# A change to a kernel

A Trainium2 kernel in raw Bass. Each change is traced through the code before it is run; then its result is given, and at the end why.

## The inputs

From the reference program:

~~~python
D_MODEL = 1024
BATCH = 1
SEQ = 2048
DEPTH = 1
HEAD_DIM = 64
MIX_WIDTH = D_MODEL
RWKV_WIDTH = MIX_WIDTH // 2
ATTN_WIDTH = MIX_WIDTH - RWKV_WIDTH
RWKV_HEADS = RWKV_WIDTH // HEAD_DIM
ATTN_Q_HEADS = ATTN_WIDTH // HEAD_DIM
ATTN_KV_HEADS = 2
ATTN_GROUP = ATTN_Q_HEADS // ATTN_KV_HEADS
DECAY_LORA = 64
ICLR_LORA = 64
GATE_LORA = 128
N_DIRS = 2
WINDOW = 128
BLOCK = 128
REL_BUCKETS = 32
REL_MAX_DIST = 128
D_FF = ((8 * D_MODEL // 3 + 127) // 128) * 128
CONV_WIDTH = 3
NORM_EPS = 1e-6
LNX_EPS = 64e-5
RWKV_SPLITS = [RWKV_WIDTH, 2 * RWKV_WIDTH, 3 * RWKV_WIDTH,
               3 * RWKV_WIDTH + DECAY_LORA, 3 * RWKV_WIDTH + DECAY_LORA + ICLR_LORA]
RWKV_COLS = 3 * RWKV_WIDTH + DECAY_LORA + ICLR_LORA + GATE_LORA
KV_COLS = ATTN_KV_HEADS * HEAD_DIM
ATTN_COLS = ATTN_WIDTH + 2 * KV_COLS
N_IN = RWKV_COLS + ATTN_COLS
kernel_name = "hybrid_rwkv7_swa_convglu_encoder"
_drawn_inputs = setup_inputs
def setup_inputs(seed: int = 0) -> dict:
    key = jax.random.key(seed)
    ks = jax.random.split(key, 26)
    L, C = DEPTH, RWKV_WIDTH
    nrm = lambda k, shape, s: jax.random.normal(k, shape, jnp.float32) * s
    return {
        "x": nrm(ks[0], (BATCH, SEQ, D_MODEL), 1.0),
        "g_mix": 1.0 + nrm(ks[1], (L, D_MODEL), 0.02),
        "w_in": nrm(ks[2], (L, D_MODEL, N_IN), D_MODEL ** -0.5),
        "mu_prev": jax.random.uniform(ks[3], (L, RWKV_COLS), jnp.float32, 0.0, 0.5),
        "mu_next": jax.random.uniform(ks[4], (L, RWKV_COLS), jnp.float32, 0.0, 0.5),
        "w0": jax.random.uniform(ks[5], (L, N_DIRS, C), jnp.float32, -6.5, -1.0),
        "w2": nrm(ks[6], (L, N_DIRS, DECAY_LORA, C), 0.1),
        "a0": nrm(ks[7], (L, N_DIRS, C), 0.3),
        "a2": nrm(ks[8], (L, N_DIRS, ICLR_LORA, C), 0.5 * ICLR_LORA ** -0.5),
        "g2": nrm(ks[9], (L, GATE_LORA, C), GATE_LORA ** -0.5),
        "k_k": 0.85 + nrm(ks[10], (L, C), 0.05),
        "k_a": 1.0 + nrm(ks[11], (L, C), 0.05),
        "r_k": nrm(ks[12], (L, RWKV_HEADS, HEAD_DIM), 0.1),
        "lnx_w": 1.0 + nrm(ks[13], (L, C), 0.02),
        "lnx_b": nrm(ks[14], (L, C), 0.01),
        "q_gain": 1.0 + nrm(ks[15], (L, HEAD_DIM), 0.02),
        "k_gain": 1.0 + nrm(ks[16], (L, HEAD_DIM), 0.02),
        "rel_bias": nrm(ks[17], (REL_BUCKETS, ATTN_Q_HEADS), 0.3),
        "sink": nrm(ks[18], (L, ATTN_Q_HEADS), 0.5),
        "w_out": nrm(ks[19], (L, MIX_WIDTH, D_MODEL), MIX_WIDTH ** -0.5),
        "g_ffn": 1.0 + nrm(ks[20], (L, D_MODEL), 0.02),
        "w_up": nrm(ks[21], (L, D_MODEL, 2 * D_FF), D_MODEL ** -0.5),
        "conv_w": nrm(ks[22], (L, CONV_WIDTH, 2 * D_FF), CONV_WIDTH ** -0.5),
        "conv_b": nrm(ks[23], (L, 2 * D_FF), 0.01),
        "w_down": nrm(ks[24], (L, D_FF, D_MODEL), D_FF ** -0.5),
    }
def setup_inputs(seed=0):
    import zlib
    import numpy as np
    out = dict(_drawn_inputs(seed))
    spreads = {}
    factors = {'g_mix': 3.504,
     'w2': 4.276,
     'lnx_w': 28.062,
     'lnx_b': 60.821,
     'q_gain': 8.0,
     'k_gain': 8.0,
     'rel_bias': 7.87,
     'sink': 8.0,
     'g_ffn': 12.647,
     'conv_b': 24.917}
    for name, (base, spread) in spreads.items():
        noise = np.random.default_rng([zlib.crc32(name.encode()), seed]).standard_normal(out[name].shape)
        drawn = base * np.exp(spread * noise) if base else spread * noise
        out[name] = __import__('jax').numpy.asarray(drawn.astype(out[name].dtype))
    for name, factor in factors.items():
        out[name] = (out[name] * factor).astype(out[name].dtype)
    return out
~~~

## The kernel

This version passes the check below. Parts that the changes do not touch are left out, as marked.

~~~python
from contextlib import ExitStack
import numpy as np
import concourse.bass as bass
from concourse import mybir
ALU = mybir.AluOpType
ACT = mybir.ActivationFunctionType
AX_X = mybir.AxisListType.X
F32 = mybir.dt.float32
F32R = mybir.dt.float32r
P = 128
T = 2048
DM = 1024
KD = DM // P
NT = 512
TN = T // NT
HD = 64
RW = 512
RU = RW // P
R_TILES = 14
AH = 8
L = 64
# ... lines 22 to 24 left out
EPS = 1e-6
LNX_EPS = 64e-5
KAPPA = float(np.exp(-0.5))
# ... lines 28 to 58 left out
def semaphores(nc, ctx, phase, names):
    return {n: ctx.enter_context(nc.semaphore(f"{phase}_{n}")) for n in names}
# ... lines 61 to 64 left out
    pe.matmul(out, w_hi, x_hi, start=start, stop=False)
    pe.matmul(out, w_hi, x_lo, start=False, stop=False)
    return pe.matmul(out, w_lo, x_hi, start=False, stop=stop)
STEP = 16
BIAS_COPIES = STEP + P // STEP - 1
def first_block(nc, K):
# ... lines 71 to 75 left out
    with ExitStack() as ctx:
        sb = lambda n, s, t=F32: ctx.enter_context(nc.sbuf_tensor("first_" + n, s, t))
        ps = lambda n, s: ctx.enter_context(nc.psum_tensor("first_" + n, s, F32))
        S = semaphores(nc, ctx, "first", [
            "const_in", "rb_in", "ones_set", "bias_row", "bias_copied", "bias_out", "gained"]
            + [f"x_in{k}" for k in range(KD)] + ["q_saved0", "q_saved1"]
            + ["x_squared", "x_summed", "x_rooted", "x_inverted", "scaled", "high", "low",
               "w_in0", "w_in1", "w_hi", "w_lo", "projected", "copied", "squared", "summed", "rooted", "inverted", "normed",
               "turned", "v_copied"])
# ... lines 85 to 101 left out
        early = K.v_tok.rearrange("p b t -> p (b t)")
        onehot, outside, row = early[0:32, 0:512], early[0:1, 512:1024], early[0:AH, 1024:1536]
        toks = lambda n: slice(n * NT, (n + 1) * NT)
        is_qk = lambda g: g >= 0 and g % MT < QK
        qk_count = lambda g: g // MT * QK + min(g % MT, QK)
        def done(eng, name, n):
            if n > 0:
                eng.wait_ge(S[name], n)
# ... lines 110 to 112 left out
        with nc.Block() as block:
            @block.sync
            def _(sp):
                def load_x(n, ks):
                    for k in ks:
                        done(sp, "low", (n - 1) * KD + k + 1)
                        sp.dma_start(xt[:, k], K.d["xT"][:, k, toks(n)]).then_inc(S[f"x_in{k}"], 16)
# ... lines 120 to 133 left out
                def body(g, n, m):
# ... lines 135 to 138 left out
                    if m >= 1 and is_qk(g - 1) and m - 1 < QK - 1:
                        q = g - 1
                        done(sp, "normed", qk_count(q) + 1)
                        sp.dma_start(K.q_dram[:, m - 1, toks(n)], raw[:, q % 2]).then_inc(
# ... lines 143 to 193 left out
            def _(act):
# ... lines 195 to 199 left out
                def root(n):
                    done(act, "x_summed", (n + 1) * KD)
                    done(act, "scaled", n * KD)
                    nc.scalar.activation(inv[:, :], p_ss[:, :], ACT.Sqrt, scale=1.0 / DM,
                                         bias=K.vec("eps")).then_inc(S["x_rooted"], 1)
                def high(n, ks):
                    for k in ks:
                        done(act, "scaled", n * KD + k + 1)
                        nc.scalar.activation(K.h_hi[:, k, toks(n)], xt[:, k], ACT.Copy,
                                             scale=K.vec("g_mix", k)).then_inc(S["high"], 1)
# ... lines 210 to 213 left out
                def head_root(g):
# ... lines 215 to 217 left out
                    nc.scalar.activation(head_inv[:, g % 2], p_heads[:, g % 2], ACT.Sqrt, scale=1.0 / HD,
                                         bias=K.vec("eps")).then_inc(S["rooted"], 1)
# ... lines 220 to 261 left out
            def _(pool):
                tt = nc.gpsimd.tensor_tensor
                def scale(n, ks):
                    for k in ks:
                        done(pool, "x_inverted", n + 1)
                        tt(xt[:, k], xt[:, k], inv[:, :], ALU.mult).then_inc(S["scaled"], 1)
                def split(g):
                    done(pool, "w_hi", g + 1)
                    tt(w_lo[:, g % 2], w[:, g % 2], w_hi[:, g % 2].bitcast(F32), ALU.subtract).then_inc(
# ... lines 271 to 280 left out
            def _(dve):
# ... lines 282 to 284 left out
                def low(n, ks):
                    for k in ks:
                        done(dve, "high", n * KD + k + 1)
                        nc.vector.scalar_tensor_tensor(
                            out=K.h_lo[:, k, toks(n)], in0=xt[:, k], scalar=K.vec("g_mix", k),
                            in1=K.h_hi[:, k, toks(n)].bitcast(F32), op0=ALU.mult,
                            op1=ALU.subtract).then_inc(S["low"], 1)
# ... lines 292 to 303 left out
                nc.vector.tensor_scalar(q_gain[:, :], K.vec("q_gain"), -HD ** -0.5, None, ALU.mult).then_inc(
# ... lines 305 to 322 left out
def attention_block(nc, K):
# ... lines 324 to 329 left out
    with ExitStack() as ctx:
        sb = lambda n, s: ctx.enter_context(nc.sbuf_tensor("attention_" + n, s, F32))
        ps = lambda n, s: ctx.enter_context(nc.psum_tensor("attention_" + n, s, F32))
        S = semaphores(nc, ctx, "attention", [
            "bias_in", "q_in0", "q_in1", "q_zeroed", "sink_set", "end_sink", "scored", "biased", "exped", "inverted",
            "scaled_pool", "scaled_dve", "turned", "copied_even", "copied_odd", "weighed", "out_copied",
            "out_saved0", "out_saved1"])
# ... lines 337 to 351 left out
        def done(eng, name, n):
            if n > 0:
                eng.wait_ge(S[name], n)
# ... lines 355 to 368 left out
        with nc.Block() as block:
# ... lines 370 to 397 left out
            def _(pe):
                def score(i, b, h):
                    lo, hi = window(b)
# ... lines 401 to 406 left out
                def turn(i, b, h):
                    lo, hi = window(b)
# ... lines 409 to 414 left out
                def weigh(i, b, h):
                    lo, hi = window(b)
# ... lines 417 to 427 left out
            def copy_turned(eng, copy, i, b, name):
                lo, hi = window(b)
                done(eng, "turned", i + 1)
                done(eng, "weighed", i // HH - 1)
                copy(prob_t[:, i // HH % 2, lo // P:hi // P, i % HH],
                     p_t[:, i % 3, lo:hi].rearrange("p (c q) -> p c q", q=P)).then_inc(S[name], 1)
            def scale_rows(eng, ops, i, b, h, name):
                lo, hi = window(b)
# ... lines 436 to 439 left out
            def _(act):
                done(act, "sink_set", 1)
                def exp(i, b, h):
                    lo, hi = window(b)
# ... lines 444 to 463 left out
            def _(pool):
                nc.gpsimd.memset(q[:, :, :, :], 0.0).then_inc(S["q_zeroed"], 1)
                def scale(i, b, h):
# ... lines 467 to 470 left out
            def _(dve):
                nc.vector.tensor_scalar(nsink[:, :], K.vec("sink"), -1.0, None, ALU.mult)
                nc.vector.tensor_scalar(s_sb[:, :, W], K.vec("sink"), -1.0, None, ALU.mult).then_inc(
# ... lines 474 to 476 left out
                def score(i, b, h):
                    lo, hi = window(b)
# ... lines 479 to 498 left out
                def scale(i, b, h):
# ... lines 500 to 503 left out
def rwkv_project_block(nc, K):
    RKV = 3 * RU
    with ExitStack() as ctx:
        sb = lambda n, s, t=F32: ctx.enter_context(nc.sbuf_tensor("rwkv_project_" + n, s, t))
        S = semaphores(nc, ctx, "rwkv_project", ["padded", "keep_a", "keep_set", "w_in", "w_hi", "w_lo"]
                       + [f"{n}{b}" for b in range(2)
                          for n in ("projected", "copied", "mixed0", "mixed1", "mixed2", "stored")]
                       + ["lora_copied", "lora_in", "w0_in"])
# ... lines 512 to 521 left out
        with nc.Block() as block:
# ... lines 523 to 549 left out
            def _(pe):
                def tile(g, b, first, last):
                    pe.wait_ge(S["w_lo"], g * 2 + b + 1)
                    for n in range(TN):
                        if not first:
                            pe.wait_ge(S[f"copied{b}"], (g - 1) * TN + n + 1)
                        toks = slice(n * NT, (n + 1) * NT)
# ... lines 557 to 562 left out
            def _(act):
# ... lines 564 to 595 left out
                nc.scalar.activation(K.xg[:, :], mix[:, 1], ACT.Sigmoid).then_inc(S["lora_copied"], 1)
                act.wait_ge(S["w0_in"], 16 * 2 * RU)
            @block.vector
            def _(dve):
                def split(m, b):
                    dve.wait_ge(S["w_hi"], m + 1)
                    nc.vector.tensor_tensor(w_lo[:, b], w[:, :, :], w_hi[:, b].bitcast(F32),
                                            ALU.subtract).then_inc(S["w_lo"], 1)
                split(0, 0)
                for b in range(2):
                    nc.vector.memset(raw[:, b, 0:T + 2:T + 1], 0.0).then_inc(S["padded"], 1)
                nc.vector.tensor_scalar(keep[:, :], mu_p, -1.0, 1.0, ALU.mult, ALU.add).then_inc(S["keep_a"], 1)
                dve.wait_ge(S["keep_a"], 1)
                nc.vector.tensor_tensor(keep[:, :], keep[:, :], mu_n, ALU.subtract).then_inc(S["keep_set"], 1)
# ... lines 610 to 631 left out
def gates_block(nc, K):
# ... lines 633 to 636 left out
    with ExitStack() as ctx:
        sb = lambda n, s: ctx.enter_context(nc.sbuf_tensor("gates_" + n, s, F32))
        ps = lambda n, s: ctx.enter_context(nc.psum_tensor("gates_" + n, s, F32))
        S = semaphores(nc, ctx, "gates", [
            "tok_lora", "iclr_lora", "ss", "csum", "sig", "iclr", "sq", "log", "inv", "row", "kk", "b1",
            "ones", "less", "csum_out", "keep", "kd", "kn", "w_in", "k_in0", "k_in1", "saved0", "saved1"])
# ... lines 643 to 660 left out
        def done(eng, name, n):
            if n > 0:
                eng.wait_ge(S[name], n)
# ... lines 664 to 666 left out
        with nc.Block() as block:
# ... lines 668 to 731 left out
            def _(act):
# ... lines 733 to 739 left out
                def roots(n):
                    for u in range(0, RU, 2):
                        done(act, "ss", n * RU + u + 2)
                        nc.scalar.activation(inv[:, u:u + 2], p_ss[:, :], ACT.Ln, bias=K.vec("tiny")).then_inc(
                            S["log"], 1)
                    done(act, "log", (n + 1) * RU // 2)
                    nc.scalar.activation(inv[:, :, :], inv[:, :, :], ACT.Exp, scale=-0.5).then_inc(S["inv"], 1)
                for g, (n, i, d, j) in enumerate(items):
# ... lines 748 to 755 left out
                    nc.scalar.activation(iclr[:, g % 3], p_iclr[:, g % 2], ACT.Sigmoid,
                                         bias=K.vec("a0", d * RU + j)).then_inc(S["iclr"], 1)
# ... lines 758 to 784 left out
            def _(dve):
                nc.vector.memset(row[64:128, :], 1.0).then_inc(S["ones"], 1)
                nc.vector.tensor_scalar(less[:, :], K.vec("k_a"), -1.0, 1.0, ALU.mult, ALU.add).then_inc(
# ... lines 788 to 812 left out
                for g, (n, i, d, u) in enumerate(items):
# ... lines 814 to 818 left out
                    nc.vector.tensor_scalar(keep[:, g % 2], iclr[:, g % 3], K.vec("k_a", u), less[:, u:u + 1],
# ... lines 820 to 826 left out
def recurrence_block(nc, K):
# ... lines 828 to 831 left out
    BL = 32
# ... lines 833 to 835 left out
    with ExitStack() as ctx:
        def sb(n, *s):
            return [ctx.enter_context(nc.sbuf_tensor(f"rec_{n}{d}", [P, *s], F32)) for d in range(2)]
        def one(n, *s):
            return ctx.enter_context(nc.sbuf_tensor("rec_" + n, [P, *s], F32))
        S = {}
        for n in ("in_even", "in_odd", "v_even", "v_odd", "y_even", "y_odd",
                  "dec", "grow", "g_copied", "x_copied", "u_copied", "m_copied", "tok_copied", "v_copied", "y_copied",
                  "spread", "ar", "diag_a", "diag_b", "ak_masked", "rb_masked", "h_added", "h_decayed",
                  "merged", "b", "k", "gram", "cross", "corner", "x", "u", "h", "ak", "rb", "tok", "y", "v"):
            S[n] = [ctx.enter_context(nc.semaphore(f"rec_{n}{d}")) for d in range(2)]
# ... lines 847 to 853 stand in the diff
        ar = sb("ar", RING, RU, 2 * L)
        bt = sb("b", RING, RU, L)
# ... lines 856 to 860 left out
        toks = sb("toks", RU, 2, L)
# ... lines 862 to 868 left out
        low = sb("low", RU, L)
# ... lines 870 to 878 left out
        bank = [[ctx.enter_context(nc.psum_tensor(f"rec_bank{j}{d}", [P, RU, P], F32)) for j in range(4)]
# ... lines 880 to 884 left out
        def given(d, f, name):
            j = 4 if name == "r" else GROUPS[d].index(name)
            return inp[d][:, f % 2, RU * j:RU * j + RU]
# ... lines 888 to 891 left out
        def done(eng, name, d, n):
            if n > 0:
                eng.wait_ge(S[name][d], n)
# ... lines 895 to 897 left out
        with nc.Block() as block:
# ... lines 899 to 1059 left out
            def _(act):
# ... lines 1061 to 1071 left out
                def decay(f, d):
                    done(act, parity("in", f), d, 32 * (f // 2 + 1))
                    done(act, "ar", d, f)
                    nc.scalar.activation(dec[d][:, :, 1:L + 1], given(d, f, "csum"), ACT.Exp,
                                         scale=-KAPPA).then_inc(S["dec"][d], 1)
                def growth(f, d):
                    done(act, "k", d, f - 1)
                    nc.scalar.activation(grow[d][:, f % 2], given(d, f, "csum"), ACT.Exp,
                                         scale=KAPPA).then_inc(S["grow"][d], 1)
                def tok_copy(c, d):
                    done(act, "tok", d, c + 1)
                    done(act, "h", d, c)
                    copy(toks[d][:, :, :, :], bank[d][3].rearrange("p u (j t) -> p u j t", j=2)).then_inc(
                        S["tok_copied"][d], 1)
                def spread(m, d):
# ... lines 1087 to 1090 left out
                    for j in range(2):
                        nc.scalar.activation(Z[d][:, :, j * BL:(j + 1) * BL], own[:, at], ACT.Copy,
                                             scale=half(j))
                    nc.scalar.activation(side[d][:, :, d * BL:(d + 1) * BL], other[:, at], ACT.Copy,
                                         scale=half(d)).then_inc(S["spread"][d], 1)
# ... lines 1096 to 1103 left out
                def cross_copy(m, d):
                    done(act, "cross", d, m + 1)
                    done(act, "corner", d, m)
                    copy(low[d][:, :, 0:BL], bank[d][1][:, :, 0:BL]).then_inc(S["m_copied"][d], 1)
# ... lines 1108 to 1121 left out
            def _(pool):
                tt = nc.gpsimd.tensor_tensor
                costs = [2 * (BL - 1 - b) * (b + 1) + 60 for b in range(BL - 1)]
                share = np.cumsum(costs) / sum(costs)
                def keys(f, d):
                    done(pool, "grow", d, f + 1)
                    done(pool, "y", d, f - RING + 1)
                    tt(bt[d][:, f % RING], given(d, f, "b1"), grow[d][:, f % 2], ALU.mult).then_inc(S["b"][d], 1)
                    tt(kt[d][:, f % RING], given(d, f, "kd"), grow[d][:, f % 2], ALU.mult).then_inc(S["k"][d], 1)
# ... lines 1131 to 1161 left out
            def _(dve):
                tt = nc.vector.tensor_tensor
                half = lambda j: mask_of("halves")[:, j:j + 1]
                STEPS = 2 * (BL - 1)
                for d in DIRS:
                    nc.vector.memset(dec[d][:, :, 0:L + 2:L + 1], 1.0).then_inc(G["init"], 1)
                    nc.vector.memset(low[d][:, :, :], 0.0).then_inc(G["init"], 1)
# ... lines 1169 to 1184 left out
                def ak_mask(c, d):
                    done(dve, "ak", d, c + 1)
                    done(dve, "y", d, c - 1)
                    tt(akrk[d][:, c % 2], bank[d][2][:, :, :], over_units(mask_of(f"both{d}")), ALU.mult).then_inc(
# ... lines 1189 to 1194 left out
                def state(c, d):
# ... lines 1196 to 1201 left out
                    if c == 0:
                        tt(new, psum, decay, ALU.mult).then_inc(S["h_decayed"][d], 1)
                        dve.sem_inc(S["h_added"][d], 1)
                        return
                    tt(new, psum, H[d][:, c % 2], ALU.add).then_inc(S["h_added"][d], 1)
                def state_decay(c, d):
# ... lines 1208 to 1211 left out
                    tt(new, new, dec_end[d][:, c].unsqueeze(2).to_broadcast([P, RU, L]), ALU.mult).then_inc(
# ... lines 1213 to 1236 left out
                def merge(m, d):
                    done(dve, "corner", d, m + 1)
                    right = slice(BL, L) if d == 0 else slice(0, BL)
                    tt(Z[d][:, :, right], bank[d][1][:, :, 0:BL], Z[d][:, :, right], ALU.add).then_inc(
                        S["merged"][d], 1)
                for c in SLOTS:
# ... lines 1243 to 1257 left out
                    if ahead:
                        for d in DIRS:
# ... lines 1260 to 1266 stand in the diff
    EARLY = 6
    LATE = 2
    SLOTS = TN * KD
    with ExitStack() as ctx:
        sb = lambda n, s, t=F32: ctx.enter_context(nc.sbuf_tensor("mix_" + n, s, t))
        ps = lambda n, s: ctx.enter_context(nc.psum_tensor("mix_" + n, s, F32))
        S = semaphores(nc, ctx, "mix", [
            "g2_in", "w_in0", "w_in1", "w_hi", "w_lo", "y_in", "k_in", "v_in", "a_in", "x_in0", "x_in1", "x_in2",
# ... lines 1275 to 1281 stand in the diff
        hi = sb("hi", [P, KD, NT], F32R)
        lo = sb("lo", [P, KD, NT], F32R)
        attn = sb("attn", [P, RU, NT])
        y = sb("y", [P, 2, CN, RU, L])
        key, rv = [mix_keys(K, d) for d in range(2)], K.rv
# ... lines 1287 to 1296 left out
        flat = lambda ap: ap.rearrange("p c m t -> p c (m t)")
        ORDER = list(range(RU, KD)) + list(range(RU))
        slots = range(-EARLY - 1, SLOTS)
# ... lines 1300 to 1305 stand in the diff
        def stage(at, body):
            if at in item_at:
# ... lines 1308 to 1310 left out
        with nc.Block() as block:
            @block.sync
            def _(sp):
# ... lines 1314 to 1316 left out
                def load_quarter(n):
# ... lines 1318 to 1320 left out
                    done(sp, "lo", n * KD)
                    for d in range(2):
                        sp.dma_start(flat(y[:, d]), K.y_dirs[d].rearrange("c p m -> p c m")[:, at]).then_inc(
# ... lines 1324 to 1326 left out
                    sp.dma_start(attn[:, :, :], K.attn_out[:, :, toks(n)]).then_inc(S["a_in"], 16)
                def load_keys(n, at, rkv, gat):
                    done(sp, "dot", n * RU)
                    for d in range(2):
                        cols = GATE[f"kd_{d}"]
                        sp.dma_start(flat(key[d]), gat[:, at, cols.start * L:cols.stop * L]).then_inc(
                            S["k_in"], 16)
                    sp.dma_start(flat(rv[:, 0]), rkv[:, at, 0:RU * L]).then_inc(S["k_in"], 16)
                    done(sp, "with_bonus", n * RU)
                    sp.dma_start(flat(rv[:, 1]), rkv[:, at, 2 * RU * L:3 * RU * L]).then_inc(S["v_in"], 16)
                def load_x(s):
                    b = s % 3
                    if s >= 3:
                        sp.wait_ge(S[f"saved{b}"], 16 * (s // 3))
                        sp.wait_ge(S["x_squared"], s - 2)
                    sp.dma_start(xt[:, b], K.d["xT"][:, s % KD, toks(s // KD)]).then_inc(S[f"x_in{b}"], 16)
# ... lines 1343 to 1346 left out
                for s in range(3):
                    load_x(s)
                for m in range(2, KD):
                    load_w(m)
                for s in range(SLOTS):
                    n, m = s // KD, s % KD
                    if m == 0 and n + 1 < TN:
                        load_quarter(n + 1)
                    done(sp, "added", s + 1)
# ... lines 1356 to 1361 stand in the diff
                            sp.dma_start(K.inv2_dram[:, toks(q)], inv[:, :]).then_inc(S["inv_saved"], 16)
                for b in range(3):
                    sp.wait_ge(S[f"saved{b}"], 16 * len(range(b, SLOTS, 3)))
                sp.wait_ge(S["inv_saved"], 16 * TN)
            @block.tensor
            def _(pe):
# ... lines 1368 to 1373 left out
                def sums(g, n, u):
# ... lines 1375 to 1380 left out
                    pe.matmul(by_chunk(p_dot[:, :]), ones, key[0][:, :, u], start=True, stop=True).then_inc(
                        S["dot"], 1)
# ... lines 1383 to 1385 left out
                    pe.matmul(p_gate[:, :], g2[:, u * P:(u + 1) * P], K.xg[:, toks(n)], start=True,
                              stop=True).then_inc(S["gate"], 1)
                def project(s):
# ... lines 1389 to 1392 left out
                    for i, k in enumerate(ORDER):
                        if m == 0:
                            done(pe, "lo", n * KD + i + 1)
                        mm = product(pe, p_out[:, s % 3], w_hi[:, m, k], w_lo[:, m, k], hi[:, k], lo[:, k],
# ... lines 1397 to 1415 left out
            def _(act):
# ... lines 1417 to 1420 left out
                def high(n):
                    for i, k in enumerate(ORDER):
                        if n >= 1:
                            done(act, "used", (n - 1) * KD + i + 1)
                        if k >= RU:
                            done(act, "a_in", 16 * (n + 1))
                            op = nc.scalar.copy(hi[:, k], attn[:, k - RU])
                        else:
                            done(act, "gated", n * RU + k + 1)
                            op = nc.scalar.copy(by_chunk(hi[:, k]), y[:, 0, :, k])
                        op.then_inc(S["hi"], 1)
# ... lines 1432 to 1436 left out
                def root(g, n, u):
                    done(act, "square_mean", g + 1)
                    nc.scalar.activation(sq[:, g % 2], p_var[:, :], ACT.Ln, scale=1.0 / HD,
                                         bias=K.vec("ln_eps")).then_inc(S["log"], 1)
                    done(act, "log", g + 1)
                    nc.scalar.activation(sq[:, g % 2], sq[:, g % 2], ACT.Exp, scale=-0.5).then_inc(S["inv"], 1)
# ... lines 1443 to 1446 left out
                def total_root(n):
                    done(act, "total", n + 1)
                    done(act, "inv_saved", 16 * n)
                    nc.scalar.activation(inv[:, :], p_total[:, :], ACT.Sqrt, scale=1.0 / DM,
                                         bias=K.vec("eps")).then_inc(S["total_root"], 1)
                for s in slots:
                    m = s % KD
                    if s >= 0 and m == 0:
                        high(s // KD)
                    if -EARLY <= s < KD - EARLY:
                        split_w(s + EARLY)
                    stage(s - 2, root)
# ... lines 1459 to 1464 stand in the diff
            @block.gpsimd
            def _(pool):
                tt = nc.gpsimd.tensor_tensor
                def sums(g, n, u):
                    done(pool, "y_in", 32 * (n + 1))
                    tt(y[:, 0, :, u], y[:, 0, :, u], y[:, 1, :, u], ALU.add).then_inc(S["both"], 1)
                    done(pool, "k_in", 48 * n)
                    tt(key[0][:, :, u], key[0][:, :, u], key[1][:, :, u], ALU.add).then_inc(S["key0"], 1)
                def gather(s):
# ... lines 1474 to 1480 left out
                    tt(total[:, :], x_sq[:, 0] if m == 1 else total[:, :], x_sq[:, s % 2], ALU.add).then_inc(
                        S["gathered"], 1)
                for s in slots:
# ... lines 1484 to 1489 stand in the diff
                stt = nc.vector.scalar_tensor_tensor
                def split_w(m):
                    done(dve, "w_hi", m + 1)
                    tt(w_lo[:, m], w[:, m % 2], w_hi[:, m].bitcast(F32), ALU.subtract).then_inc(S["w_lo"], 1)
                def low(n):
                    for i, k in enumerate(ORDER):
                        done(dve, "hi", n * KD + i + 1)
                        if k >= RU:
                            op = tt(lo[:, k], attn[:, k - RU], hi[:, k].bitcast(F32), ALU.subtract)
                        else:
                            op = tt(by_chunk(lo[:, k]), y[:, 0, :, k], by_chunk(hi[:, k].bitcast(F32)),
                                    ALU.subtract)
                        op.then_inc(S["lo"], 1)
                def centre(g, n, u):
                    done(dve, "mean", g + 1)
                    stt(out=y[:, 0, :, u], in0=by_chunk(p_mean[:, :]), scalar=-1.0 / HD, in1=y[:, 0, :, u],
                        op0=ALU.mult, op1=ALU.add).then_inc(S["centred"], 1)
                    done(dve, "key0", g + 1)
                    stt(out=key[0][:, :, u], in0=key[0][:, :, u], scalar=K.vec("r_k", u), in1=rv[:, 0, :, u],
                        op0=ALU.mult, op1=ALU.mult).then_inc(S["key1"], 1)
                def gated(g, n, u):
                    done(dve, "dot", g + 1)
                    done(dve, "v_in", 16 * n)
                    tt(rv[:, 1, :, u], by_chunk(p_dot[:, :]), rv[:, 1, :, u], ALU.mult).then_inc(S["bonus"], 1)
                    done(dve, "inv", g + 1)
                    stt(out=y[:, 0, :, u], in0=y[:, 0, :, u], scalar=K.vec("lnx_w", u),
# ... lines 1516 to 1518 left out
                    stt(out=y[:, 0, :, u], in0=y[:, 0, :, u], scalar=K.vec("lnx_b", u), in1=rv[:, 1, :, u],
                        op0=ALU.add, op1=ALU.add).then_inc(S["with_bonus"], 1)
                    done(dve, "with_bonus", g + 1)
                    done(dve, "gate", g + 1)
                    tt(y[:, 0, :, u], y[:, 0, :, u], by_chunk(p_gate[:, :]), ALU.mult).then_inc(S["gated"], 1)
                def add_x(s):
# ... lines 1525 to 1529 left out
                    done(dve, f"x_in{s % 3}", 16 * (s // 3 + 1))
                    tt(xt[:, s % 3], p_out[:, s % 3], xt[:, s % 3], ALU.add).then_inc(S["added"], 1)
# ... lines 1532 to 1534 left out
                for s in slots:
                    if s >= 0 and s % KD == 0:
                        low(s // KD)
# ... lines 1538 to 1540 left out
                        split_w(s + EARLY)
                    stage(s - 2, gated)
# ... lines 1543 to 1548 stand in the diff
    with ExitStack() as ctx:
        sb = lambda n, s, t=F32: ctx.enter_context(nc.sbuf_tensor("up_" + n, s, t))
# ... lines 1551 to 1553 left out
        S = semaphores(nc, ctx, "up", by_dve + by_act + by_pe + [
            "w_in", "w_hi", "w_lo", "padded", "saved", "x_in0", "x_in1", "inv_in", "x_scaled", "h_hi", "h_lo"])
# ... lines 1556 to 1558 left out
        raw = sb("raw", [P, 2, T + 2])
        con = sb("con", [P, 2, T])
        sig = sb("sig", [P, T])
        p_u = ctx.enter_context(nc.psum_tensor("up_p", [P, 2, TN, NT], F32))
        w_dram = K.d["w_up"].rearrange("i p k c -> p i (k c)")
        cw = lambda tap, half, j: K.vecs[:, bass.ds(j + (K.vec_at["conv_w"][0] + (2 * tap + half) * FT), 1)]
# ... lines 1565 to 1570 stand in the diff
                body(j, False)
            body(FT - 1, True)
        with nc.Block() as block:
            @block.sync
            def _(sp):
                sp.sem_inc(S["saved"], 16)
                def load(item):
                    sp.dma_start(w[:, :, :].rearrange("p k c -> p (k c)"),
# ... lines 1579 to 1586 stand in the diff
                def store(j):
                    sp.wait_ge(S["act1"], j + 2)
                    sp.dma_start(K.act_out.rearrange("j p t -> p j t")[:, bass.ds(j, 1), :],
                                 con[:, 1]).then_inc(S["saved"], 16)
# ... lines 1591 to 1600 stand in the diff
                        load(half + 2)
                    store(0)
# ... lines 1603 to 1610 left out
            @block.tensor
            def _(pe):
# ... lines 1613 to 1627 stand in the diff
                        pe.wait_ge(S["w_lo"], j * 2 + half + 1)
                        for n in range(TN):
                            pe.wait_ge(S["copied_" + c], j * TN + n + 1)
                            quarter(half, n)
                pairs(pe, first, body)
# ... lines 1633 to 1642 stand in the diff
            def _(act):
                for c in "gv":
                    act.sem_inc(S["copied_" + c], TN)
                prime(act, [S["sig"]])
                def split(item, half):
                    act.wait_ge(S["w_in"], item * 16 + 16)
# ... lines 1649 to 1656 stand in the diff
                    act.wait_ge(S["proj_" + c], j * TN + n + 2)
                    nc.scalar.copy(raw[:, half, 1 + n * NT:1 + (n + 1) * NT],
# ... lines 1659 to 1661 left out
                    act.wait_ge(S["act0"], j + 1)
                    nc.scalar.activation(sig[:, :], con[:, 0], ACT.Sigmoid).then_inc(S["sig"], 1)
# ... lines 1664 to 1670 stand in the diff
                            high(n + 1)
                        for half in range(2):
# ... lines 1673 to 1689 left out
            def _(dve):
                prime(dve, [S[n] for n in by_dve])
                def split(item, half):
                    dve.wait_ge(S["w_hi"], item + 1)
                    nc.vector.tensor_tensor(w_lo[:, half], w[:, :, :], w_hi[:, half].bitcast(F32),
                                            ALU.subtract).then_inc(S["w_lo"], 1)
# ... lines 1696 to 1704 stand in the diff
                    dve.wait_ge(S["copied_" + c], j * TN + 2 * TN)
                    dve.wait_ge(S["act1"], j + 1)
                    if c == "v":
                        dve.wait_ge(S["saved"], j * 16 + 16)
                    nc.vector.tensor_scalar(con[:, half], raw[:, half, 1:T + 1], cw(1, half, j),
                                            cb(half, j), ALU.mult, ALU.add).then_inc(S["c0" + c], 1)
                    dve.wait_ge(S["c0" + c], j + 2)
                    stt(out=con[:, half], in0=raw[:, half, 0:T], scalar=cw(0, half, j), in1=con[:, half],
                        op0=ALU.mult, op1=ALU.add).then_inc(S["c1" + c], 1)
                    dve.wait_ge(S["c1" + c], j + 2)
                    stt(out=con[:, half], in0=raw[:, half, 2:T + 2], scalar=cw(2, half, j),
# ... lines 1716 to 1721 left out
                    nc.vector.tensor_tensor(con[:, 1], con[:, 0], con[:, 1], ALU.mult).then_inc(S["act1"], 1)
                def first():
# ... lines 1724 to 1730 stand in the diff
                    taps(0, 0)
                    split(2, 0)
# ... lines 1733 to 1742 left out
def down_block(nc, K):
    SLOTS = FT // 2
    with ExitStack() as ctx:
        sb = lambda n, s, t=F32: ctx.enter_context(nc.sbuf_tensor("down_" + n, s, t))
        S = semaphores(nc, ctx, "down", [f"w_in{k}" for k in range(FT)] + [f"act_in{k}" for k in range(SLOTS)]
                       + ["x_in", "w_hi", "w_lo", "act_hi", "act_lo", "summed", "added", "saved"])
# ... lines 1749 to 1754 left out
        xt = sb("x2", [P, KD, NT])
        total = sb("total", [P, KD, NT])
        p_d = ctx.enter_context(nc.psum_tensor("down_p", [P, KD, NT], F32))
        act_dram = K.act_out.rearrange("j p t -> p j t")
        x2_dram = K.x2_dram.rearrange("m p t -> p m t")
# ... lines 1760 to 1764 left out
        with nc.Block() as block:
            @block.sync
            def _(sp):
# ... lines 1768 to 1776 left out
                sp.dma_start(xt[:, :, :], x2_dram[:, :, 0:NT]).then_inc(S["x_in"], 16)
                def body(n, last):
# ... lines 1779 to 1791 left out
                    if not last:
                        sp.dma_start(xt[:, :, :], x2_dram[:, :, bass.ds(after, NT)]).then_inc(
# ... lines 1794 to 1828 left out
            def _(dve):
                dve.sem_inc(S["added"], KD)
                def split(n, k):
                    dve.wait_ge(S["w_hi"], n * FT + k + 1)
                    nc.vector.tensor_tensor(w_lo[:, k % 2], w[:, k], w_hi[:, k % 2].bitcast(F32),
                                            ALU.subtract).then_inc(S["w_lo"], 1)
                    dve.wait_ge(S["act_hi"], n * FT + k + 1)
                    nc.vector.tensor_tensor(at_lo[:, k % 2], at[:, k % SLOTS], at_hi[:, k % 2].bitcast(F32),
                                            ALU.subtract).then_inc(S["act_lo"], 1)
                def body(n, last):
# ... lines 1839 to 1842 left out
                    dve.wait_ge(S["x_in"], n * 16 + 16)
# ... lines 1844 to 1851 left out
VECS = dict(eps=1, g_mix=KD, g_ffn=KD, mu_prev=R_TILES, mu_next=R_TILES, q_gain=1, k_gain=1, k_k=RU, k_a=RU,
            r_k=RU, lnx_w=RU, lnx_b=RU, w0=2 * RU, a0=2 * RU, sink=AH, tiny=1, ln_eps=1,
            conv_w=3 * 2 * FT, conv_b=2 * FT)
def build(nc, d, out):
    K = Kit()
    K.nc = nc
    K.d = d
    K.out = out
    cat, ncst = columns_at(CONST_COLS)
    vat, nvec = columns_at(VECS)
    K.vec_at = vat
    K.bias_rows = nc.dram_tensor("bias_rows", [AH, BIAS_COPIES, 512], F32, kind=d["_scratch"]).ap()
    K.rkv = nc.dram_tensor("rkv_chunks", [NCH, P, 3 * RU, L], F32, kind=d["_scratch"]).ap()
    K.gates = nc.dram_tensor("gate_chunks", [NCH, P, len(GATES) * RU, L], F32, kind=d["_scratch"]).ap()
    K.q_dram = nc.dram_tensor("q_dram", [P, AH // 2, T], F32, kind=d["_scratch"]).ap()
    K.attn_out = nc.dram_tensor("attn_out", [P, RU, T], F32, kind=d["_scratch"]).ap()
    K.y_dirs = nc.dram_tensor("y_dirs", [2, NCH, P, RU * L], F32, kind=d["_scratch"]).ap()
    K.x2_dram = nc.dram_tensor("x2_dram", [KD, P, T], F32, kind=d["_scratch"]).ap()
    K.inv2_dram = nc.dram_tensor("inv2_dram", [P, T], F32, kind=d["_scratch"]).ap()
    K.act_out = nc.dram_tensor("act_out", [FT, P, T], F32, kind=d["_scratch"]).ap()
    with ExitStack() as ctx:
        sb = lambda n, s: ctx.enter_context(nc.sbuf_tensor(n, s, F32))
        K.consts = sb("consts_sb", [P, ncst])
        K.vecs = sb("vecs_sb", [P, nvec])
        K.const = lambda n: K.consts[:, cat[n][0]:cat[n][1]]
        K.vec = lambda n, i=None: (K.vecs[:, vat[n][0]:vat[n][1]] if i is None
                                   else K.vecs[:, vat[n][0] + i:vat[n][0] + i + 1])
        phases(nc, K)
def phases(nc, K):
    hold = lambda n, s, t=F32, side="left": nc.sbuf_tensor(n, s, t, side=side)
    wide = [P, KD, T]
    right, small = ExitStack(), ExitStack()
    with hold("h_hi", wide, F32R) as K.h_hi, hold("h_lo", wide, F32R) as K.h_lo:
        with hold("k_t", [P, T]) as K.k_t, hold("v_tok", [P, NB, P]) as K.v_tok:
            first_block(nc, K)
            attention_block(nc, K)
        K.xg = right.enter_context(hold("xg", [P, T], F32, "right"))
        K.xw = small.enter_context(hold("xw", [P, T], F32, "right"))
        K.lora = small.enter_context(hold("lora", [P, 4, RW], F32, "right"))
        rwkv_project_block(nc, K)
# ... lines 1892 to 1903 stand in the diff
    import concourse.bacc as _bacc
# ... lines 1905 to 1908 left out
    def columns(a, n):
        return a.reshape(n, 128).T
# ... lines 1911 to 1920 left out
    vec = dict(eps=full(EPS), tiny=full(1e-12), ln_eps=full(LNX_EPS),
               g_mix=columns(g["g_mix"][0], KD), g_ffn=columns(g["g_ffn"][0], KD),
# ... lines 1923 to 1935 left out
    laid = dict(
        consts=consts, masks=masks, onehot=onehot, outside=outside,
        vecs=_np.concatenate([vec[n] for n in VECS], 1),
        xT=g["x"][0].T.reshape(KD, 128, T).transpose(1, 0, 2),
# ... lines 1940 to 1951 left out
    out = nc.dram_tensor("out_dram", (KD, 128, T), _mybir.dt.float32, kind="ExternalOutput").ap()
# ... lines 1953 to 1955 left out
~~~

## The check

Each version is built for the chip and then run in the instruction-level simulator with its race detector on. The run must end, and the outputs must be finite and agree with the reference within bounds. A version can fail by a data race, a semaphore race, a deadlock, NaN or inf, wrong values, a read of memory that it has not written, or a refusal by the build. The simulator fills memory that was never written with NaN and refuses most reads of bytes that still belong to an earlier tile.

## Change 1, to the kernel above

~~~diff
--- before.py
+++ after.py
@@ -847,7 +847,7 @@
         G = {n: ctx.enter_context(nc.semaphore("rec_" + n)) for n in
              ("init", "mask_in", "turned", "solved", "returned", "step", "eye_zero", "eye_set", "first_quarter_in")}
         INIT = 8 + 2 * 4
-        inp = K.inp
+        inp = [K.inp[:, d] for d in range(2)]
         vin = sb("vin", 2, RU, L)
         dec = sb("dec", RU, L + 2)
         grow = sb("grow", 2, RU, L)
@@ -1260,7 +1260,7 @@
                             merge(c + 1, d)
         end_phase(nc, {(n, d): s[d] for n, s in S.items() for d in range(2)} | G)
 def mix_keys(K, d):
-    flat = K.inp[d].rearrange("p b m t -> p (b m t)")
+    flat = K.inp[:, d].rearrange("p b m t -> p (b m t)")
     return flat[:, 0:NT * RU].rearrange("p (c m t) -> p c m t", m=RU, t=L)
 def mix_block(nc, K):
     CN = NT // L
@@ -1275,7 +1275,7 @@
             "saved0", "saved1", "saved2", "both", "key0", "mean", "centred", "squared", "key1",
             "square_mean", "dot", "gate", "log", "inv", "norm0", "bonus", "with_bonus", "gated", "hi", "lo",
             "used", "summed", "added", "x_squared", "gathered", "total", "total_root", "total_inv",
-            "inv_saved"])
+            "inv_saved", "early_in", "early_scaled", "early_hi", "early_lo"])
         w = sb("w", [P, 2, KD, P])
         w_hi = sb("w_hi", [P, KD, KD, P], F32R)
         w_lo = sb("w_lo", [P, KD, KD, P], F32R)
@@ -1300,6 +1300,12 @@
         first = lambda n: -EARLY if n == 0 else (n - 1) * KD + LATE
         item_at = {first(n) + u: (n * RU + u, n, u) for n in range(TN) for u in range(RU)}
         toks = lambda n: slice(n * NT, (n + 1) * NT)
+        x0 = y.rearrange("p j c m t -> p (j c m t)").rearrange("p (k t) -> p k t", t=NT)
+        h0_hi, h0_lo, inv0 = K.h0_hi, K.h0_lo, K.inv0
+        EARLY_AT = (TN - 1) * KD + 2
+        def early(s, lag):
+            k = (s - EARLY_AT - lag) * 2
+            return range(k, k + 2) if 0 <= k < KD else ()
         def done(eng, name, n):
             if n > 0:
                 eng.wait_ge(S[name], n)
@@ -1356,6 +1362,13 @@
                     sp.dma_start(K.x2_dram[m][:, toks(n)], xt[:, s % 3]).then_inc(S[f"saved{s % 3}"], 16)
                     if s + 3 < SLOTS:
                         load_x(s + 3)
+                    if s == EARLY_AT - 1:
+                        done(sp, "lo", TN * KD)
+                        done(sp, "dot", TN * RU)
+                        sp.wait_ge(S["inv_saved"], 16)
+                        sp.dma_start(inv0[:, :], K.inv2_dram[:, 0:NT]).then_inc(S["early_in"], 16)
+                        sp.dma_start(x0, K.x2_dram.rearrange("m p t -> p m t")[:, :, 0:NT]).then_inc(
+                            S["early_in"], 16)
                     if m == 3 and n >= 1 or s == SLOTS - 1:
                         for q in ([n - 1] if m == 3 else [n]):
                             done(sp, "total_inv", q + 1)
@@ -1459,6 +1472,11 @@
                     if s >= 0:
                         square_x(s)
                     stage(s, square)
+                    for k in early(s, 1):
+                        done(act, "with_bonus", TN * RU)
+                        done(act, "early_scaled", k + 1)
+                        nc.scalar.activation(h0_hi[:, k], x0[:, k], ACT.Copy,
+                                             scale=K.vec("g_ffn", k)).then_inc(S["early_hi"], 1)
                     if s > KD and m == 1:
                         total_root(s // KD - 1)
                 total_root(TN - 1)
@@ -1484,6 +1502,9 @@
                     stage(s + 1, sums)
                     if s >= 0:
                         gather(s)
+                    for k in early(s, 0):
+                        done(pool, "early_in", 32)
+                        tt(x0[:, k], x0[:, k], inv0[:, :], ALU.mult).then_inc(S["early_scaled"], 1)
             @block.vector
             def _(dve):
                 tt = nc.vector.tensor_tensor
@@ -1543,6 +1564,10 @@
                     if s >= 0:
                         add_x(s)
                     stage(s, centre)
+                    for k in early(s, 2):
+                        done(dve, "early_hi", k + 1)
+                        stt(out=h0_lo[:, k], in0=x0[:, k], scalar=K.vec("g_ffn", k), in1=h0_hi[:, k].bitcast(F32),
+                            op0=ALU.mult, op1=ALU.subtract).then_inc(S["early_lo"], 1)
                 invert(TN - 1)
         end_phase(nc, S)
 def up_block(nc, K):
@@ -1565,6 +1590,10 @@
         cb = lambda half, j: K.vecs[:, bass.ds(j + (K.vec_at["conv_b"][0] + half * FT), 1)]
         x2 = lambda k: con[:, k // 4, (k % 4) * NT:(k % 4 + 1) * NT]
         toks = lambda n: slice(n * NT, (n + 1) * NT)
+        def h_at(n, k):
+            if n == 0:
+                return K.h0_hi[:, k], K.h0_lo[:, k]
+            return K.h_hi[:, k, toks(n - 1)], K.h_lo[:, k, toks(n - 1)]
         def pairs(eng, first, body):
             first()
             with eng.Fori(1, FT - 1) as j:
@@ -1579,8 +1608,8 @@
                                  w_dram[:, bass.ds(item, 1), :]).then_inc(S["w_in"], 16)
                 def load_x(n):
                     for i in range(2):
-                        if n >= 1:
-                            sp.wait_ge(S["h_lo"], (n - 1) * KD + 4 * i + 4)
+                        if n >= 2:
+                            sp.wait_ge(S["h_lo"], (n - 2) * KD + 4 * i + 4)
                         sp.dma_start(con[:, i].rearrange("p (k t) -> p k t", t=NT),
                                      K.x2_dram.rearrange("m p t -> p m t")[:, 4 * i:4 * i + 4, toks(n)]).then_inc(
                             S[f"x_in{i}"], 16)
@@ -1591,10 +1620,10 @@
                 def first():
                     load(0)
                     sp.dma_start(sig[:, :], K.inv2_dram[:, :]).then_inc(S["inv_in"], 16)
-                    load_x(0)
+                    load_x(1)
                     sp.wait_ge(S["w_lo"], 1)
                     load(1)
-                    for n in range(1, TN):
+                    for n in range(2, TN):
                         load_x(n)
                     for half in range(2):
                         sp.wait_ge(S["w_lo"], half + 2)
@@ -1613,15 +1642,16 @@
                 prime(pe, [S[n] for n in by_pe])
                 def quarter(half, n):
                     for k in range(KD):
+                        x_hi, x_lo = h_at(n, k)
                         mm = product(pe, p_u[:, half, n], w_hi[:, half, k], w_lo[:, half, k],
-                                     K.h_hi[:, k, toks(n)], K.h_lo[:, k, toks(n)], k == 0, k == KD - 1)
+                                     x_hi, x_lo, k == 0, k == KD - 1)
                     mm.then_inc(S["proj_" + "gv"[half]], 1)
                 def first():
                     for n in range(TN):
                         for half in range(2):
                             pe.wait_ge(S["w_lo"], half + 1)
-                            if half == 0:
-                                pe.wait_ge(S["h_lo"], (n + 1) * KD)
+                            if half == 0 and n > 0:
+                                pe.wait_ge(S["h_lo"], n * KD)
                             quarter(half, n)
                 def body(j, last):
                     for half, c in enumerate("gv"):
@@ -1633,10 +1663,10 @@
             @block.gpsimd
             def _(pool):
                 pool.wait_ge(S["inv_in"], 16)
-                for n in range(TN):
+                for n in range(1, TN):
                     for k in range(KD):
                         if k % 4 == 0:
-                            pool.wait_ge(S[f"x_in{k // 4}"], 16 * (n + 1))
+                            pool.wait_ge(S[f"x_in{k // 4}"], 16 * n)
                         nc.gpsimd.tensor_tensor(x2(k), x2(k), sig[:, toks(n)], ALU.mult).then_inc(
                             S["x_scaled"], 1)
             @block.scalar
@@ -1649,8 +1679,8 @@
                     nc.scalar.copy(w_hi[:, half], w[:, :, :]).then_inc(S["w_hi"], 1)
                 def high(n):
                     for k in range(KD):
-                        act.wait_ge(S["x_scaled"], n * KD + k + 1)
-                        nc.scalar.activation(K.h_hi[:, k, toks(n)], x2(k), ACT.Copy,
+                        act.wait_ge(S["x_scaled"], (n - 1) * KD + k + 1)
+                        nc.scalar.activation(K.h_hi[:, k, toks(n - 1)], x2(k), ACT.Copy,
                                              scale=K.vec("g_ffn", k)).then_inc(S["h_hi"], 1)
                 def take(half, j, n):
                     c = "gv"[half]
@@ -1664,7 +1694,6 @@
                 def first():
                     split(0, 0)
                     act.wait_ge(S["padded"], 2)
-                    high(0)
                     split(1, 1)
                     for n in range(TN):
                         if n + 1 < TN:
@@ -1696,9 +1725,9 @@
                 stt = nc.vector.scalar_tensor_tensor
                 def low(n):
                     for k in range(KD):
-                        dve.wait_ge(S["h_hi"], n * KD + k + 1)
-                        stt(out=K.h_lo[:, k, toks(n)], in0=x2(k), scalar=K.vec("g_ffn", k),
-                            in1=K.h_hi[:, k, toks(n)].bitcast(F32), op0=ALU.mult,
+                        dve.wait_ge(S["h_hi"], (n - 1) * KD + k + 1)
+                        stt(out=K.h_lo[:, k, toks(n - 1)], in0=x2(k), scalar=K.vec("g_ffn", k),
+                            in1=K.h_hi[:, k, toks(n - 1)].bitcast(F32), op0=ALU.mult,
                             op1=ALU.subtract).then_inc(S["h_lo"], 1)
                 def taps(half, j):
                     c = "gv"[half]
@@ -1724,7 +1753,6 @@
                     split(0, 0)
                     for half in range(2):
                         nc.vector.memset(raw[:, half, 0:T + 2:T + 1], 0.0).then_inc(S["padded"], 1)
-                    low(0)
                     split(1, 1)
                     for n in range(1, TN):
                         low(n)
@@ -1892,12 +1920,19 @@
     gates_block(nc, K)
     small.close()
     K.rv = right.enter_context(hold("rv", [P, 2, T // TN // L, RU, L], F32, "right"))
-    K.inp = [right.enter_context(hold(f"rec_inp{d}", [P, 2, 5 * RU, L], F32, "right")) for d in range(2)]
+    K.inp = right.enter_context(hold("rec_inp", [P, 2, 2, 5 * RU, L], F32, "right"))
+    right.close()
+    K.xg = right.enter_context(hold("xg_again", [P, T], F32, "right"))
+    K.h0_hi = right.enter_context(hold("h0_hi", [P, KD, NT], F32R, "right"))
+    K.h0_lo = right.enter_context(hold("h0_lo", [P, KD, NT], F32R, "right"))
+    K.inv0 = right.enter_context(hold("inv0", [P, NT], F32, "right"))
+    right.enter_context(hold("rec_inp_rest", [P, NT], F32, "right"))
     recurrence_block(nc, K)
     mix_block(nc, K)
+    later = [P, KD, T - NT]
+    with hold("h2_hi", later, F32R) as K.h_hi, hold("h2_lo", later, F32R) as K.h_lo:
+        up_block(nc, K)
     right.close()
-    with hold("h2_hi", wide, F32R) as K.h_hi, hold("h2_lo", wide, F32R) as K.h_lo:
-        up_block(nc, K)
     down_block(nc, K)
 def kernel(**inputs):
     import numpy as _np
~~~

### Trace

1. The hunks, in order.
 - Recurrence: `inp` becomes two views of one tensor `K.inp[:, d]`.
 - `mix_keys`: the same indexing change.
 - Mix semaphores: four added (`early_in`, `early_scaled`, `early_hi`, `early_lo`).
 - Mix names: `x0` (a view of `y`), `h0_hi`, `h0_lo`, `inv0`, `EARLY_AT`, `early`.
 - Mix sync: two loads at `s == EARLY_AT - 1`. Mix scalar, gpsimd and vector: scale, high and low for quarter 0.
 - Up: `h_at`; quarter 0 dropped from `load_x`, the Pool loop, `high` and `low`; counts shifted by one quarter.
 - `phases`: `rv` and `rec_inp` are allocated, `right` is closed, five tensors are allocated over them, and `right` stays open through `up_block`.

2. The overlay, sizes per partition. `xg` is 2048 floats. `rv` is [2, 8, 4, 64] = 4096 floats and `rec_inp` is [2, 2, 20, 64] = 5120, together 9216. The new set is `xg_again` 2048, then 4096 + 4096 + 512 + 512 = 9216. `small` was closed earlier, so `rv` sat directly next to `xg`. Allocated in the same order on the same side, `xg_again` lands on `xg`, `h0_hi` exactly on `rv`, and `h0_lo`, `inv0` and `rec_inp_rest` on `rec_inp`.

3. Who writes `xg_again` before the PE reads `K.xg[:, toks(n)]`? The bytes are written in `rwkv_project_block` by `nc.scalar.activation(K.xg[:, :], mix[:, 1], ACT.Sigmoid)` under the earlier handle. Nothing between writes that range: `xw`, `lora`, `rv` and `rec_inp` lie beside it. The bytes are therefore written and hold the right values; only the name differs. A plain raw tensor is an address, so this holds unless reads are policed by name.

4. Are recurrence and mix confused by using released handles `K.rv` and `K.inp`? The new names are first touched in mix at slot 25, so until then the old contents are undisturbed. The view `inp[d]`, read as `inp[d][:, f % 2, ...]`, has shape [P, 2, 20, 64], as before. `mix_keys` flattens a contiguous 2560 floats and takes 2048.

5. The early schedule. TN = 4, KD = 8, SLOTS = 32, `EARLY_AT` = 26. Lag 0 (Pool) gives k = 0,1 at s = 26 and 6,7 at s = 29. Lag 1 (Activation) runs 27 to 30. Lag 2 (Vector) runs 28 to 31, with k = 6,7 at 31. All eight are covered and the last falls inside the loop.

6. Sync at s = 25: is `y` free for `x0`? `done(sp, "lo", TN * KD)` asks for 32. `low(3)` runs at slot 24 and each step waits on `hi`, so the Activation copies out of `y` are over too. The Pool additions and centre, square and gated work on quarter 3 precede `gated`, which `high` awaits. The last `load_quarter` is n = 3, issued at slot 16. `y` is dead.

7. Are the bytes under `inv0` free? They lie in a key region. `done(sp, "dot", TN * RU)` waits for 16, and the dot matmul is the last reader of `key[0]`. It needs the `key1` product on Vector, which waited on Pool's `key0` add, the last reader of `key[1]`. This also frees the bytes that `h0_lo` takes, through `early_in`, `early_scaled` and `early_hi`.

8. Is quarter 0 of `x2_dram` complete? The stores of slots 0 to 7 increment `saved{b}`. Before the new block `load_x(26)`, `load_x(27)` and `load_x(28)` have waited on 16·8, 16·9 and 16·9. Those cover slots up to 23, 24 and 25 on the three buffers, so all eight stores have landed. The Trainium skill's DMA page says only the completion count orders a dependent DMA, and the count is taken here.

9. Can `sp.wait_ge(S["inv_saved"], 16)` be met by the wrong store? Stores for q = 0 (slot 11) and q = 1 (slot 19) are issued by then, and the page warns about two transfers in flight sharing one semaphore. Store q = 1 waits for `total_inv` 2, which follows `total_root(1)`, which did `done(act, "inv_saved", 16 * n)` with n = 1. So q = 0 had reached 16 before q = 1 was issued. No ambiguity. `early_in` takes two transfers but is waited only at 32.

10. `h0_hi` over `rv`: Activation does `done(act, "with_bonus", TN * RU)`; the operation that increments it is the last reader of `rv[:, 1]`, and `rv[:, 0]` was read earlier in `centre`. Item 15 sits at slot 21, so `gated` runs at slot 23, before slot 27. No cycle: Pool at 26 needs sync at 25, Activation at 27 needs Pool at 26, Vector at 28 needs Activation at 27, and sync at 25 needs `added` 26, `x_squared` 26 and work through slot 24.

11. Operands. Pool multiplies SBUF by SBUF; Activation writes F32R with a per-partition scale; Vector's `scalar_tensor_tensor` has the form used in `first_block`. `x0[:, k]` is [P, 512] within 4096 contiguous floats. No PSUM is involved.

12. `early_lo` has no waiter, and PE reads `h0_lo` in the next phase. Vector's later `invert(TN - 1)` is in the same strict FIFO, and sync waits for `inv_saved` 64, which depends on it. The block's end and `end_phase` also stand between; their lines are left out.

13. Up block counts. `load_x(1)` has no wait; n = 2 waits `h_lo` 4 and 8; n = 3 waits 12 and 16. Pool waits 16, 32, 48. `high(1)` waits `x_scaled` 1 to 8, `low(1)` waits `h_hi` 1 to 8, PE at n = 1 waits `h_lo` 8 and at n = 3 waits 24, the total. `high(n + 1)` gives 1 to 3. `toks(n - 1)` spans 0 to 1536, the width of `later`. Dropping `high(0)` and `low(0)` leaves `split(1, 1)` fed by `load(1)`, issued after `w_lo` 1, so the start does not lock. PE at n = 0 needs no `h_lo`, since `h0` is finished.

14. Space in up: 98304 for `h2`, 45056 on the right, 20480 if `w`, `w_hi` and `w_lo` have the shapes their uses imply, 16400, 16384 and 8192 for `raw`, `con` and `sig`, about 1076 for `vecs`. The sum is 205892 against roughly 212992, leaving about 7100 bytes for `consts_sb`, whose width is left out. Recurrence and mix do not grow.

15. The forecast is a pass. The riskiest new access is the load into `x0` and `inv0` over `y` and the keys, closed by the `lo`, `dot` and `inv_saved` waits. The remaining doubts are the read through `xg_again`, which rests on the same address, and the unseen constant width.

Verdict before the run: it passes the check (chance of passing: 75 in 100).

### Result

The version read memory that it had not written, or went out of bounds.

~~~text
RuntimeError: Attempt to read data for sbuf tensor xg_again (id: 55) accessed memory that's potentially conflicting with
  - xg (line 1916, 
~~~

## Trying a fix

The read is made through `xg_again` (id 55); line 1916 belongs to `xg`, the `hold("xg", ...)` line, and the message is cut after it. `rwkv_project_block` writes the sigmoid through `xg`. The change then closes the whole of `right`, `xg` included, and binds `K.xg` to `xg_again` at the same address. Nothing writes through that handle, so the gate matmul on `K.xg[:, toks(n)]` in mix reads bytes that still belong to `xg`. Step 3 has the address right but rests on reads not being policed by tensor. The repair must read the gate input through the tensor that wrote it. Keeping `xg` open and closing only `rv` and `rec_inp` does so without a copy. The other overlaid tensors that are read, `h0_hi`, `h0_lo` and `inv0`, are written through their own handles first.

~~~diff
--- before.py
+++ after.py
@@ -1920,8 +1920,8 @@
     gates_block(nc, K)
     small.close()
-    K.rv = right.enter_context(hold("rv", [P, 2, T // TN // L, RU, L], F32, "right"))
-    K.inp = right.enter_context(hold("rec_inp", [P, 2, 2, 5 * RU, L], F32, "right"))
-    right.close()
-    K.xg = right.enter_context(hold("xg_again", [P, T], F32, "right"))
+    over = ExitStack()
+    K.rv = over.enter_context(hold("rv", [P, 2, T // TN // L, RU, L], F32, "right"))
+    K.inp = over.enter_context(hold("rec_inp", [P, 2, 2, 5 * RU, L], F32, "right"))
+    over.close()
     K.h0_hi = right.enter_context(hold("h0_hi", [P, KD, NT], F32R, "right"))
     K.h0_lo = right.enter_context(hold("h0_lo", [P, KD, NT], F32R, "right"))
~~~

`K.xg` stays the written tensor, and `over` is closed in stack order beside it, so the four following tensors keep their addresses and the space total does not move. Recurrence ran before the reported read, which speaks for the released `rec_inp` handle. Still unproven are most of the reads through `rv`, the late `x0` and `h0` traffic, and the phase end behind the unwaited `early_lo`. The counts for them hold, so a pass is likely. Chance of passing: 84 in 100.

The patched version passed the check.

The pass confirms the cause for the check; the patched version was not run on a chip. By the code the patch only quiets the check: the instructions and the addresses stay as they were, and the gate input is only read under the name that wrote it. The pass also settles, for the check, what the forecast left open: most of the reads through `rv`, the late `x0` and `h0` traffic and the phase end behind `early_lo`. No hunk was tested alone. No order is added and nothing of the change is given up. The printed code shows no other place to mend.

## Why change 1 failed

The rule that decides the case is stated with the check: most reads of bytes that still belong to an earlier tile are refused. That ownership follows the tensor that wrote them, not the address, is inferred from the message and from the pass of the patch. Before the change `K.xg` was bound once and stayed open in `right` through the mix phase, so the write and the read went through one tensor.

On the chip no wrong value would follow, provided the allocator gives the same address: no printed write in between goes to that range. That is inferred from the code and not run.

On a chip. Only the checker objects to this; by the code and the pages no harm to the result on a chip follows (not run).

The trace in hindsight. Step 3 went wrong, though it asked the right question: it closed with "this holds unless reads are policed by name". The statement of the check already answers that, so the read should have been followed to a refusal. Step 15 repeats the doubt and still forecasts a pass.

Step 4 calls `K.rv` and `K.inp` released handles and answers that their contents are undisturbed; the patched version also closes them before the recurrence and passes, so that part does no harm. Its sentence that the new names are first touched at slot 25 is false for `xg_again`: the gate matmul reads `K.xg` for every item, and `gated` waits for item 0's at slot -4. The deciding counts of steps 5 to 10 and 13 hold.

To carry over. When a change releases a tensor and allocates another over the same bytes to carry its contents on, look for a write under the new name before the first read, since this simulator ties written bytes to the tensor that wrote them.
